# A change to a kernel

A Trainium2 kernel in Tile. Each change is traced through the code before it is run; then its result is given, and at the end why.

## The reference

~~~python
import math
import jax, jax.numpy as jnp
from jax import lax
import numpy as np
D_MODEL = 2048
BATCH = 1
SEQ = 512
DEPTH = 1
CHUNK = 64
N_META = 16
HEAD_DIM = 128
SB_HEADS = 8
FOX_HEADS = 8
SB_WIDTH = SB_HEADS * HEAD_DIM
FOX_WIDTH = FOX_HEADS * HEAD_DIM
MIX_WIDTH = SB_WIDTH + FOX_WIDTH
C_IN = 3 * SB_WIDTH + 4 * FOX_WIDTH + FOX_HEADS
Q_BLOCK = 128
PEER_HEADS = 8
PEER_TOPK = 16
N_KEYS = 128
N_EXPERTS = N_KEYS * N_KEYS
D_KEY = 256
PEER_BLOCK = 128
EPS = 1e-6
kernel_name = "hymba_sbfox_peer_block"
def rms_norm(x, gain):
    xf = x.astype(jnp.float32)
    y = xf * lax.rsqrt(jnp.mean(xf * xf, axis=-1, keepdims=True) + EPS)
    return y.astype(x.dtype) * gain
def to_query_blocks(a):
    b, l = a.shape[:2]
    return jnp.moveaxis(a.reshape((b, l // Q_BLOCK, Q_BLOCK) + a.shape[2:]), 1, 0)
def from_query_blocks(a):
    a = jnp.moveaxis(a, 0, 1)
    b, nb, qb = a.shape[:3]
    return a.reshape(b, nb * qb, -1)
def stick_breaking_attention(q, k, v):
    L = k.shape[1]
    k_pos = jnp.arange(L)
    scale = 1.0 / math.sqrt(HEAD_DIM)
    starts = jnp.arange(L // Q_BLOCK, dtype=jnp.int32) * Q_BLOCK
    def block(args):
        qb, start = args
        q_pos = start + jnp.arange(Q_BLOCK)
        z = jnp.einsum('bqhd,bkhd->bhqk', qb, k).astype(jnp.float32) * scale
        visible = k_pos[None, :] < q_pos[:, None]
        log_1mb = jnp.where(visible, jax.nn.log_sigmoid(-z), 0.0)
        after = lax.cumsum(log_1mb, axis=3, reverse=True) - log_1mb
        w = jnp.where(visible, jnp.exp(jax.nn.log_sigmoid(z) + after), 0.0)
        return jnp.einsum('bhqk,bkhd->bqhd', w.astype(v.dtype), v)
    out = lax.map(block, (to_query_blocks(q), starts))
    return from_query_blocks(out)
def forgetting_attention(q, k, v, log_f):
    L = k.shape[1]
    k_pos = jnp.arange(L)
    scale = 1.0 / math.sqrt(HEAD_DIM)
    cum_f = lax.cumsum(log_f, axis=1)
    cum_f_k = jnp.transpose(cum_f, (0, 2, 1))
    starts = jnp.arange(L // Q_BLOCK, dtype=jnp.int32) * Q_BLOCK
    def block(args):
        qb, fq, start = args
        q_pos = start + jnp.arange(Q_BLOCK)
        z = jnp.einsum('bqhd,bkhd->bhqk', qb, k).astype(jnp.float32) * scale
        logits = z + jnp.transpose(fq, (0, 2, 1))[..., None] - cum_f_k[:, :, None, :]
        visible = k_pos[None, :] <= q_pos[:, None]
        p = jax.nn.softmax(jnp.where(visible, logits, -jnp.inf), axis=-1)
        return jnp.einsum('bhqk,bkhd->bqhd', p.astype(v.dtype), v)
    out = lax.map(block, (to_query_blocks(q), to_query_blocks(cum_f), starts))
    return from_query_blocks(out)
def mixer_sublayer(h, w_in, b_forget, fox_q_gain, fox_k_gain, sb_out_gain, fox_out_gain, w_out):
    B, L, _ = h.shape
    proj = h @ w_in
    s3 = 3 * SB_WIDTH
    sb_q, sb_k, sb_v, fq, fk, fv, fgate, flogit = jnp.split(
        proj,
        [SB_WIDTH, 2 * SB_WIDTH, s3, s3 + FOX_WIDTH, s3 + 2 * FOX_WIDTH,
         s3 + 3 * FOX_WIDTH, s3 + 4 * FOX_WIDTH],
        axis=-1)
    def heads(a, n):
        return a.reshape(B, L, n, HEAD_DIM)
    sb = stick_breaking_attention(heads(sb_q, SB_HEADS), heads(sb_k, SB_HEADS), heads(sb_v, SB_HEADS))
    log_f = jax.nn.log_sigmoid((flogit + b_forget).astype(jnp.float32))
    fox = forgetting_attention(rms_norm(heads(fq, FOX_HEADS), fox_q_gain),
                               rms_norm(heads(fk, FOX_HEADS), fox_k_gain),
                               heads(fv, FOX_HEADS), log_f)
    merged = jnp.concatenate(
        [rms_norm(sb, sb_out_gain),
         rms_norm(fox, fox_out_gain) * jax.nn.sigmoid(fgate)], axis=-1)
    return merged @ w_out
def peer_sublayer(h, w_query, sub_keys, u, v):
    B, L, D = h.shape
    blocks = h.reshape(-1, PEER_BLOCK, D)
    def block(hb):
        q = (hb @ w_query).reshape(PEER_BLOCK, PEER_HEADS, 2, D_KEY // 2)
        s = jnp.einsum('thpc,hpnc->thpn', q, sub_keys).astype(jnp.float32)
        top_s, top_i = lax.top_k(s, PEER_TOPK)
        cand_s = (top_s[:, :, 0, :, None] + top_s[:, :, 1, None, :]).reshape(PEER_BLOCK, PEER_HEADS, -1)
        cand_i = (top_i[:, :, 0, :, None] * N_KEYS + top_i[:, :, 1, None, :]).reshape(PEER_BLOCK, PEER_HEADS, -1)
        best_s, best_j = lax.top_k(cand_s, PEER_TOPK)
        idx = jnp.take_along_axis(cand_i, best_j, axis=-1)
        g = jax.nn.softmax(best_s, axis=-1)
        u_sel = jnp.take(u, idx, axis=0)
        a = jax.nn.gelu(jnp.einsum('thkd,td->thk', u_sel, hb), approximate=False)
        v_sel = jnp.take(v, idx, axis=0)
        return jnp.einsum('thk,thkd->td', (g * a).astype(hb.dtype), v_sel)
    return lax.map(block, blocks).reshape(B, L, D)
def setup_inputs(seed: int = 0) -> dict:
    key = jax.random.key(seed)
    ks = jax.random.split(key, 15)
    f32 = jnp.float32
    nrm = lambda k, shape, s: jax.random.normal(k, shape, f32) * s
    gain = lambda k, shape: 1.0 + 0.02 * jax.random.normal(k, shape, f32)
    return {
        "x": nrm(ks[0], (BATCH, SEQ, D_MODEL), 1.0),
        "meta_tokens": nrm(ks[1], (N_META, D_MODEL), 1.0),
        "norm_mix": gain(ks[2], (DEPTH, D_MODEL)),
        "w_in": nrm(ks[3], (DEPTH, D_MODEL, C_IN), D_MODEL ** -0.5),
        "b_forget": jax.random.uniform(ks[4], (DEPTH, FOX_HEADS), f32, 1.0, 4.0),
        "fox_q_gain": gain(ks[5], (DEPTH, HEAD_DIM)),
        "fox_k_gain": gain(ks[6], (DEPTH, HEAD_DIM)),
        "sb_out_gain": gain(ks[7], (DEPTH, SB_WIDTH)),
        "fox_out_gain": gain(ks[8], (DEPTH, FOX_WIDTH)),
        "w_out": nrm(ks[9], (DEPTH, MIX_WIDTH, D_MODEL), MIX_WIDTH ** -0.5),
        "norm_ffn": gain(ks[10], (DEPTH, D_MODEL)),
        "peer_w_query": nrm(ks[11], (DEPTH, D_MODEL, PEER_HEADS * D_KEY), D_MODEL ** -0.5),
        "peer_sub_keys": nrm(ks[12], (DEPTH, PEER_HEADS, 2, N_KEYS, D_KEY // 2), (D_KEY // 2) ** -0.5),
        "peer_u": nrm(ks[13], (DEPTH, N_EXPERTS, D_MODEL), D_MODEL ** -0.5),
        "peer_v": nrm(ks[14], (DEPTH, N_EXPERTS, D_MODEL), PEER_HEADS ** -0.5),
    }
def reference(x, meta_tokens, norm_mix, w_in, b_forget, fox_q_gain, fox_k_gain,
              sb_out_gain, fox_out_gain, w_out, norm_ffn, peer_w_query, peer_sub_keys,
              peer_u, peer_v):
    B, S, D = x.shape
    l_pad = ((S + N_META + Q_BLOCK - 1) // Q_BLOCK) * Q_BLOCK
    meta = jnp.broadcast_to(meta_tokens[None].astype(x.dtype), (B, N_META, D))
    pad = jnp.zeros((B, l_pad - S - N_META, D), x.dtype)
    h = jnp.concatenate([meta, x, pad], axis=1)
    for l in range(DEPTH):
        h = h + mixer_sublayer(rms_norm(h, norm_mix[l]), w_in[l], b_forget[l],
                               fox_q_gain[l], fox_k_gain[l], sb_out_gain[l],
                               fox_out_gain[l], w_out[l])
        h = h + peer_sublayer(rms_norm(h, norm_ffn[l]), peer_w_query[l],
                              peer_sub_keys[l], peer_u[l], peer_v[l])
    return h[:, N_META:N_META + S]
_drawn_inputs = setup_inputs
def setup_inputs(seed=0):
    import zlib
    import numpy as np
    out = dict(_drawn_inputs(seed))
    spreads = {}
    factors = {'fox_q_gain': 4.804,
     'fox_k_gain': 4.974,
     'sb_out_gain': 8.268,
     'fox_out_gain': 15.421,
     'norm_ffn': 8.418}
    for name, (base, spread) in spreads.items():
        noise = np.random.default_rng([zlib.crc32(name.encode()), seed]).standard_normal(out[name].shape)
        drawn = base * np.exp(spread * noise) if base else spread * noise
        out[name] = __import__('jax').numpy.asarray(drawn.astype(out[name].dtype))
    for name, factor in factors.items():
        out[name] = (out[name] * factor).astype(out[name].dtype)
    return out
~~~

## The kernel

This version passes the check below. Parts that the changes do not touch are left out, as marked.

~~~python
import math
from contextlib import ExitStack
import concourse.bass as bass
import concourse.tile as tile
from concourse import mybir
from concourse.masks import make_identity
from concourse._compat import with_exitstack
F32 = mybir.dt.float32
F32R = mybir.dt.float32r
BF16 = mybir.dt.bfloat16
I32 = mybir.dt.int32
U32 = mybir.dt.uint32
AF = mybir.ActivationFunctionType
OP = mybir.AluOpType
AX = mybir.AxisListType
PSUM = bass.MemoryType.PSUM
DRAM = bass.MemoryType.DRAM
P = 128
T = 512
NM = 16
S = T + NM
D = 2048
KD = D // P
NH = 8
NTB = T // P
TOPK = 16
PH = 8
TD0 = 128
TD = T - TD0
NDB = TD // P
EPS = 1e-6
NEG = -1e30
H = D // 2
NAP = 8
JC = 16
LEAD = JC // 2 + 1
NSC = 6
AHEAD = 3
class Lanes:
    def __init__(self):
        self.q = {}
    def add(self, lane, gen, wait, m=False):
        self.q.setdefault(lane, []).append([gen, wait, m])
    def busy(self, lane):
        return bool(self.q.get(lane))
    def _step(self, lane):
        t = self.q[lane][0]
        try:
            t[1], t[2] = next(t[0])
        except StopIteration:
            self.q[lane].pop(0)
            return True
        return False
    def piece(self):
        m_used = False
        for lane in list(self.q):
            if not self.q[lane]:
                continue
            if self.q[lane][0][1] > 0:
                self.q[lane][0][1] -= 1
            while self.q[lane]:
                t = self.q[lane][0]
                if t[1] > 0 or (t[2] and m_used):
                    break
                m_used = m_used or t[2]
                self._step(lane)
    def catch_up(self, lane, n):
        while len(self.q.get(lane, ())) > n:
            self._step(lane)
    def drain(self):
        while any(self.q.values()):
            for lane in list(self.q):
                if self.q[lane]:
                    self._step(lane)
@with_exitstack
def hymba_peer(ctx: ExitStack, tc: tile.TileContext, xT, w_in, w_fl, b_fg, g_mix, g_q, g_k, g_merge,
               w_out, g_ffn, w_q, keysT, uT, u, v, out, dbg=None):
    nc = tc.nc
    dbg = dbg or {}
    def pool(name, bufs=1, **kw):
        return tc.tile_pool(name=name, bufs=bufs, **kw)
# ... lines 82 to 87 left out
    g_scr = scr.tile([P, P, TD], F32, name="g_scr")
    a_scr = scr.tile([P, P, TD], F32, name="a_scr")
    h_scr = scr.tile([T, D], F32, name="h_scr")
    nc.scalar.preload_act_table_set("natural_log_exp_and_others")
    ident = cst.tile([P, P], F32, name="ident")
    make_identity(nc, ident)
    identb = cst.tile([P, P], BF16, name="identb")
# ... lines 95 to 99 left out
    ones = cst.tile([P, P], F32, name="ones")
    nc.vector.memset(ones, 1.0)
    eps = cst.tile([P, 1], F32, name="eps")
    nc.vector.memset(eps, EPS)
    tmpc = tmpp.tile([P, P], F32, name="tmpc")
    nones = fc.tile([P, P], F32R, name="nones")
    nc.vector.memset(tmpc, -1.0)
    nc.vector.tensor_copy(nones, tmpc)
    ntri = fc.tile([P, P], F32R, name="ntri")
    tmpd = tmpp.tile([P, P], F32, name="tmpd")
    nc.gpsimd.affine_select(tmpd, tmpc, pattern=[[-1, P]], compare_op=OP.is_ge, fill=0.0,
                            base=0, channel_multiplier=1)
    nc.vector.tensor_copy(ntri, tmpd)
    msb = fc.tile([P, 2 * P], BF16, name="msb")
    nc.gpsimd.memset(msb, 0.0)
    nc.gpsimd.affine_select(msb, msb, pattern=[[1, 2 * P]], compare_op=OP.is_gt, fill=NEG,
                            base=-P, channel_multiplier=-1)
    mfx = fc.tile([P, P], BF16, name="mfx")
    nc.gpsimd.memset(mfx, 0.0)
    nc.gpsimd.affine_select(mfx, mfx, pattern=[[-1, P]], compare_op=OP.is_ge, fill=NEG,
                            base=0, channel_multiplier=1)
    sel = fc.tile([NH, NH], F32R, name="sel")
    self32 = tmpp.tile([NH, NH], F32, name="self32")
    nc.vector.memset(self32, -1.0)
    nc.gpsimd.affine_select(self32, self32, pattern=[[-1, NH]], compare_op=OP.is_equal, fill=0.0,
                            base=0, channel_multiplier=1)
    nc.vector.tensor_copy(sel, self32)
    iota16 = cst.tile([P, TOPK], F32, name="iota16")
    nc.gpsimd.iota(iota16, pattern=[[1, TOPK]], base=0, channel_multiplier=0,
                   allow_small_or_imprecise_dtypes=True)
    tcol = cst.tile([P, NDB], F32, name="tcol")
    nc.gpsimd.iota(tcol, pattern=[[P, NDB]], base=0, channel_multiplier=1,
                   allow_small_or_imprecise_dtypes=True)
    zero = cst.tile([P, P], F32, name="zero")
    nc.vector.memset(zero, 0.0)
    tmp.close()
    gmix = cst.tile([P, KD], F32, name="gmix")
    gffn = cst.tile([P, KD], F32, name="gffn")
    gmer = cst.tile([P, KD], F32, name="gmer")
    gq = cst.tile([P, 1], F32, name="gq")
    gqs = cst.tile([P, 1], F32, name="gqs")
    scale = 1.0 / math.sqrt(P)
    gk = cst.tile([P, 1], F32, name="gk")
    bfg = cst.tile([NH, 1], F32, name="bfg")
    def rsqrt(pl, ss, n, shape, tag):
        def tl(n):
            if callable(pl):
                return pl(shape, F32, n + tag)
            return pl.tile(shape, F32, name=n + tag, tag=n, bufs=1)
# ... lines 149 to 157 left out
        return y
    def split(hi, lo, src, lo_eng=None):
        nc.scalar.copy(hi, src)
        (lo_eng or nc.vector).tensor_tensor(lo, src, hi.bitcast(F32), op=OP.subtract)
    lanes = Lanes()
    ordered = {mybir.EngineType.PE, mybir.EngineType.Pool}
# ... lines 164 to 168 left out
    def pj(name):
        return psF.tile([P, 512], F32, name=name, tag="pj", bufs=4)
    def pmisc(name):
        return psF.tile([P, 512], F32, name=name, tag="m", bufs=1)
    def project(wsrc, hh, hl, ranges, nm, lo_eng=None, ps=None, hfs=(0, 1)):
        ps = ps or [pj(f"pj_{nm}_{i}") for i in range(len(ranges))]
        for hf in hfs:
            wr = wp.tile([P, KD // 2, P], F32, name=f"wr_{nm}_{hf}", tag="wr", bufs=2)
            nc.sync.dma_start(wr, wsrc[:, hf * 8:hf * 8 + 8, :])
            for qd in range(2):
                wh = wp.tile([P, 4, P], F32R, name=f"wh_{nm}_{hf}{qd}", tag="wh", bufs=4)
                wl = wp.tile([P, 4, P], F32R, name=f"wl_{nm}_{hf}{qd}", tag="wl", bufs=4)
                split(wh, wl, wr[:, qd * 4:qd * 4 + 4, :], lo_eng)
                for kk in range(4):
                    k = hf * 8 + qd * 4 + kk
                    for n, (wt, ht) in enumerate(((wh, hh), (wh, hl), (wl, hh))):
                        for i, (lo, hi) in enumerate(ranges):
                            nc.tensor.matmul(ps[i][:, :hi - lo], wt[:, kk, :], ht[k][:, lo:hi],
                                             start=(k == 0 and n == 0), stop=(k == KD - 1 and n == 2))
                lanes.piece()
        return ps
    with ExitStack() as fctx:
        rawx = ExitStack()
        raw = rawx.enter_context(pool("raw", 16))
        KV = [(0, 264), (264, 528)]
        QR = [(NM, S)]
        raws = [None] * 16
        with ExitStack() as actx:
            at = actx.enter_context(pool("at", 2))
            qk = actx.enter_context(pool("qk", 1))
            def t2(shape, dtype, name):
                return at.tile(shape, dtype, name=name, tag="t2", bufs=15)
            hh, hl = [], []
            flr = raw.tile([P, KD, NH], F32, name="flr", tag="raw")
            flh = raw.tile([P, KD, NH], F32R, name="flh", tag="raw")
            fll = raw.tile([P, KD, NH], F32R, name="fll", tag="raw")
            ssq = raw.tile([P, S], F32, name="ssq", tag="raw")
            rstd = raw.tile([P, S], F32, name="rstd", tag="rstd", bufs=1)
            fps = [psZ.tile([P, 512], F32, name=f"pfl{i}", tag="z") for i in range(2)]
            q0 = pj("pq0")
            wq0 = {}
            for k in range(KD):
                if k % 8 == 0:
                    wr = wp.tile([P, KD // 2, P], F32, name=f"wr_q0_{k}", tag="wr", bufs=2)
                x = raw.tile([P, S], F32, name=f"xr{k}", tag="raw")
                nc.sync.dma_start(x, xT[:, k, :])
                if k == 0:
                    nc.sync.dma_start(gmix, g_mix)
                if k % 8 == 0:
                    for y in range(k, k + 8, 4):
                        nc.sync.dma_start(wr[:, y - k:y - k + 4, :], w_in[0][:, y:y + 4, :])
                        if y == 0:
                            nc.sync.dma_start(flr, w_fl)
                if k % 4 == 0:
                    wh = wp.tile([P, 4, P], F32R, name=f"wh_q0_{k}", tag="wh", bufs=4)
                    wl = wp.tile([P, 4, P], F32R, name=f"wl_q0_{k}", tag="wl", bufs=4)
                    split(wh, wl, wr[:, k % 8:k % 8 + 4, :])
                    if k == 0:
                        split(flh, fll, flr)
                sq = t2([P, S], F32, f"sq{k}")
                nc.scalar.activation(sq, x, AF.Square)
                if k == 0:
                    nc.gpsimd.tensor_copy(ssq, sq)
                else:
                    nc.gpsimd.tensor_tensor(ssq, ssq, sq, op=OP.add)
                xg = t2([P, S], F32, f"xg{k}")
                nc.vector.tensor_scalar(xg, x, gmix[:, k:k + 1], None, op0=OP.mult)
                a = big.tile([P, S], F32R, name=f"hh{k}", tag="hh")
                b = big.tile([P, S], F32R, name=f"hl{k}", tag="hl")
                split(a, b, xg)
                hh.append(a)
                hl.append(b)
                for n, (wt, ft, ht) in enumerate(((wh, flh, a), (wh, flh, b), (wl, fll, a))):
                    se = dict(start=(k == 0 and n == 0), stop=(k == KD - 1 and n == 2))
                    nc.tensor.matmul(q0, wt[:, k % 4, :], ht[:, NM:], **se)
                    for i, (lo, hi) in enumerate(KV):
                        nc.tensor.matmul(fps[i][:NH, :264], ft[:, k, :], ht[:, lo:hi], **se)
            for t, src in ((gq, g_q), (gk, g_k), (bfg, b_fg), (gmer, g_merge), (gffn, g_ffn)):
                nc.sync.dma_start(t, src)
            nc.vector.tensor_scalar(gqs, gq, scale, None, op0=OP.mult)
            for i, (lo, hi) in enumerate(KV):
# ... lines 250 to 255 left out
            fb_ = raw.tile([NH, S], F32, name="fb", tag="raw")
# ... lines 257 to 259 left out
            fa_ = raw.tile([NH, S], F32, name="fa", tag="raw")
# ... lines 261 to 265 left out
            fc_ = raw.tile([NH, S], F32, name="fc", tag="raw")
            nc.vector.tensor_tensor_scan(fc_, fb_, fa_, 0.0, op0=OP.mult, op1=OP.add)
            fch = qk.tile([NH, S], F32R, name="fch")
            fcl = qk.tile([NH, S], F32R, name="fcl")
            split(fch, fcl, fc_)
            ssg = [raw.tile([P, T], F32, name=f"ssg{i}", tag="ssm", bufs=2) for i in range(2)]
            def qk_tiles(h):
                r = {}
                for nm, w in (("q", T), ("k", S)):
                    r[nm + "h"] = at.tile([P, w], F32R, name=f"{nm}h{h}", tag=nm + "h")
                    r[nm + "l"] = at.tile([P, w], F32R, name=f"{nm}l{h}", tag=nm + "l")
                return r
# ... lines 278 to 281 left out
                def g():
                    pm = pmisc(f"pv{c}").rearrange("p (b d) -> p b d", d=P)
                    for b in range(4):
                        nc.tensor.transpose(pm[:, b, :], vt[:, NM + b * P:NM + b * P + P], ident)
                    split(vh[:, :4, :], vl[:, :4, :], pm)
                    yield 1, True
                    pm = pmisc(f"pvm{c}")
                    nc.tensor.transpose(pm[:NM, :P], vt[:, :NM], ident)
                    split(vh[:NM, 4, :], vl[:NM, 4, :], pm[:NM, :P])
                return g()
            def v_tiles(c):
                lanes.catch_up("att", 1)
                return (at.tile([P, 5, P], F32R, name=f"vh{c}", tag="vh"),
                        at.tile([P, 5, P], F32R, name=f"vl{c}", tag="vl"))
            def finish_head(c, po):
                r = raw.tile([P, T], F32, name=f"o{c}", tag="raw")
                raws[c] = r
                nc.scalar.copy(r, po)
                sg = ssg[c // 8]
                if c % 8 == 0:
                    nc.gpsimd.tensor_tensor(sg, r, r, op=OP.mult)
                else:
                    sq = t2([P, T], F32, f"osq{c}")
                    nc.gpsimd.tensor_tensor(sq, r, r, op=OP.mult)
                    nc.gpsimd.tensor_tensor(sg, sg, sq, op=OP.add)
            def pass3(ah, al, bh, bl):
                return ((ah, bh), (ah, bl), (al, bh))
            units = [(P, 512, [(2, 0, 256), (3, 256, 256)]), (P, 384, [(1, 0, 128)]),
                     (P, 512, [(0, 0, 0)]), (NM, 512, [(4, 0, 0)])]
            def sb_att(c, q, vh, vl):
                zs, sps, wts = {}, {}, {}
                po = []
                def zmm(ui):
                    rows, w, blks = units[ui]
                    z = zs[ui] = psZ.tile([P, 512], F32, name=f"z{c}_{ui}", tag="z")
# ... lines 317 to 360 left out
                def av(ui):
                    rows, w, blks = units[ui]
                    if ui == 0:
                        po.append(psF.tile([P, 512], F32, name=f"po{c}", tag="o", bufs=1))
                    wh, wl = wts[ui]
                    for bi, (b, off, t0) in enumerate(blks):
                        n = T - t0
                        for pi, (vv, ww) in enumerate(pass3(vh[:rows, b, :], vl[:rows, b, :], wh, wl)):
                            f = ui == 0 and bi == 0 and pi == 0
                            nc.tensor.matmul(po[0][:, t0:], vv, ww[:rows, off:off + n],
                                             start=f, stop=True, skip_group_check=not f)
# ... lines 372 to 390 left out
            def sb_head(h):
                c = h
                q = qk_tiles(c)
                ps = project(w_in[h], hh, hl, QR, f"sq{h}") if h else [q0]
                x = t2([P, T], F32, f"xq{c}")
                nc.vector.scalar_tensor_tensor(x, ps[0], scale, rstd[:, NM:], op0=OP.mult, op1=OP.mult)
                split(q["qh"], q["ql"], x)
                ps = project(w_in[8 + h], hh, hl, KV, f"sk{h}")
                x = t2([P, S], F32, f"xk{c}")
                for i, (lo, hi) in enumerate(KV):
                    nc.vector.tensor_tensor(x[:, lo:hi], ps[i][:, :264], rstd[:, lo:hi], op=OP.mult)
                split(q["kh"], q["kl"], x)
                ps = project(w_in[16 + h], hh, hl, KV, f"sv{h}")
                vh, vl = v_tiles(c)
                lanes.add("misc", v_natural(c, ps, vh, vl), 1, True)
                lanes.add("att", sb_att(c, q, vh, vl), 1)
            def fox_norm(h, nm, ps, rng, gn, q):
# ... lines 408 to 416 left out
                def g():
                    for i, (lo, hi) in enumerate(rng):
                        w = hi - lo
                        x, sq = xs[i]
                        pm = pmisc(f"pn{nm}{h}{i}")
                        nc.tensor.matmul(pm[:, :w], ones, sq[:, :w], start=True, stop=True)
                        y = rsqrt(t2, pm[:, :w], P, [P, w], f"{nm}{h}{i}")
                        nc.vector.scalar_tensor_tensor(x[:, :w], x[:, :w], gn, y, op0=OP.mult, op1=OP.mult)
                        split(q[nm + "h"][:, lo - off:hi - off], q[nm + "l"][:, lo - off:hi - off], x[:, :w])
                        if i + 1 < len(rng):
                            yield 1, True
                return g()
            def fox_att(h, q, vh, vl):
                c = 8 + h
                pts = [[at.tile([P, T - b * P], F32R, name=f"p{x}{c}{b}", tag=f"p{x}{b}", bufs=1)
# ... lines 432 to 434 left out
                def zmm(tb):
                    wd = NM + P * (tb + 1)
                    rngs = [(0, wd)] if wd <= 512 else [(0, 272), (272, wd)]
                    zs = []
                    for ri, (lo, hi) in enumerate(rngs):
                        z = psZ.tile([P, 512], F32, name=f"fz{c}{tb}{ri}", tag="z")
# ... lines 441 to 450 left out
                    mx = at.tile([P, 4], F32, name=f"mx{c}{tb}", tag="mx", bufs=4)
                    for ri, (lo, hi) in enumerate(rngs):
                        nc.vector.reduce_max(mx[:, ri:ri + 1], zs[ri][:, :hi - lo], axis=AX.X)
                    if len(rngs) == 2:
                        nc.vector.tensor_tensor(mx[:, 0:1], mx[:, 0:1], mx[:, 1:2], op=OP.max)
                    nc.vector.tensor_scalar(mx[:, 2:3], mx[:, 0:1], -1.0, None, op0=OP.mult)
                    sm = at.tile([P, 4], F32, name=f"sm{c}{tb}", tag="sm", bufs=4)
                    pn = pns[tb] = t2([P, S], F32, f"pn{c}{tb}")
# ... lines 459 to 463 left out
                    nc.vector.reciprocal(sm[:, 2:3], sm[:, 0:1])
                    nc.vector.tensor_scalar(pn[:, :wd], pn[:, :wd], sm[:, 2:3], None, op0=OP.mult)
                def tr(tb):
                    pn = pns[tb]
                    pm = pmisc(f"pt{c}{tb}") if tb < 3 else psZ.tile([P, 512], F32, name=f"pt{c}{tb}", tag="z")
                    for b in range(tb + 1):
                        nc.tensor.transpose(pm[:, b * P:b * P + P], pn[:, NM + b * P:NM + b * P + P], ident)
                    for b in range(tb + 1):
                        o = (tb - b) * P
                        split(pts[0][b][:, o:o + P], pts[1][b][:, o:o + P], pm[:, b * P:b * P + P])
                zmm(0)
                zmm(1)
# ... lines 476 to 486 left out
                for tb in range(NTB):
                    nc.tensor.transpose(pm[:NM, tb * P:tb * P + P], pns[tb][:, :NM], ident)
                split(pmt[0], pmt[1], pm[:NM, :])
                yield 2, False
                po = psF.tile([P, 512], F32, name=f"po{c}", tag="o", bufs=1)
                for b in (4, 0, 1, 2, 3):
                    rows = NM if b == 4 else P
                    t0 = 0 if b == 4 else b * P
                    ph, pl_ = (pmt[0], pmt[1]) if b == 4 else (pts[0][b], pts[1][b])
                    for pi, (vv, ww) in enumerate(pass3(vh[:rows, b, :], vl[:rows, b, :], ph, pl_)):
                        f = b == 4 and pi == 0
                        nc.tensor.matmul(po[:, t0:], vv, ww, start=f, stop=True, skip_group_check=not f)
                finish_head(c, po)
            def fox_head(h):
                c = 8 + h
                q = qk_tiles(c)
                for nm, ct, rng, gn in (("q", 24 + h, QR, gqs), ("k", 32 + h, KV, gk)):
                    ps = project(w_in[ct], hh, hl, rng, f"f{nm}{h}")
                    lanes.add("misc", fox_norm(h, nm, ps, rng, gn, q), 2 if h == 0 else 1, True)
                ps = project(w_in[40 + h], hh, hl, KV, f"fv{h}")
                vh, vl = v_tiles(c)
                lanes.add("misc", v_natural(c, ps, vh, vl), 1, True)
                lanes.add("att", fox_att(h, q, vh, vl), 1)
            def gate(h, ge):
                lo_eng = None if h < 3 else nc.gpsimd
                mul_eng = nc.gpsimd if h < 2 else nc.vector
                ps = project(w_in[48 + h], hh, hl, QR, f"fg{h}", lo_eng)
                nc.vector.tensor_tensor(ge, ps[0], rstd[:, NM:], op=OP.mult)
                nc.scalar.activation(ge, ge, AF.Exp, scale=-1.0)
                nc.vector.tensor_scalar(ge, ge, 1.0, None, op0=OP.add)
                nc.vector.reciprocal(ge, ge)
                mul_eng.tensor_tensor(raws[8 + h], raws[8 + h], ge, op=OP.mult)
            def clear(q):
                n = P // NH // 2
                nc.gpsimd.dma_start(g_scr[q * n:q * n + n].rearrange("j i t -> (j i t)").rearrange("(p m t) -> p m t", p=P, t=P),
                                  zero.unsqueeze(1).to_broadcast([P, n * NDB, P]))
            for h in range(NH):
                sb_head(h)
                clear(h)
            for h in range(NH):
                fox_head(h)
                clear(NH + h)
            for h in range(4):
                gate(h, t2([P, T], F32, f"ge{h}"))
            lanes.drain()
        fcx.close()
        pr = ctx.enter_context(pool("pr", 1, side="right"))
        hbn = pr.tile([P, D], F32, name="hbn")
        acc = pr.tile([P, D], F32, name="acc")
        g0 = pr.tile([P, P], F32, name="g0")
        dots = pr.tile([P, 2, PH, TOPK], F32, name="dots")
        coef = pr.tile([P, PH, TOPK], F32, name="coef")
        idx0 = pr.tile([P, P], I32, name="idx0")
        bh, bl = [], []
        with ExitStack() as mctx:
            mg = mctx.enter_context(pool("mg", 16))
            mt = mctx.enter_context(pool("mt", 2))
            mh, ml = [None] * KD, [None] * KD
            def merge(i):
                ps = psF.tile([P, 512], F32, name=f"pgs{i}", tag="o", bufs=1)
                nc.tensor.matmul(ps, ones, ssg[i], start=True, stop=True)
                rs = rsqrt(mt, ps, NH * P, [P, T], f"g{i}")
                for h in range(NH):
                    c = i * 8 + h
                    m = mt.tile([P, T], F32, name=f"mx{c}", tag="mx", bufs=2)
                    nc.vector.scalar_tensor_tensor(m, raws[c], gmer[:, c:c + 1], rs, op0=OP.mult, op1=OP.mult)
                    mh[c] = mg.tile([P, T], F32R, name=f"mh{c}", tag="mh")
                    ml[c] = raw.tile([P, T], F32R, name=f"ml{c}", tag="raw")
                    split(mh[c], ml[c], m)
                    yield 1, False
            lanes.add("mrg", merge(0), 0)
            for h in range(4, NH):
                gate(h, mt.tile([P, T], F32, name=f"ge{h}", tag="ge"))
# ... lines 560 to 562 left out
            ss2 = mt.tile([P, T], F32, name="ss2", bufs=1)
            def residual(c, ps):
                x = mt.tile([P, T], F32, name=f"xres{c}", tag="mx", bufs=2)
                nc.sync.dma_start(x, xT[:, c, NM:])
                r = mt.tile([P, T], F32, name=f"h2_{c}", tag="h2")
                nc.vector.tensor_tensor(r, ps[0], x, op=OP.add)
                hg = mt.tile([P, T], F32, name=f"hg{c}", tag="hg", bufs=1)
                nc.vector.tensor_scalar(hg, r, gffn[:, c:c + 1], None, op0=OP.mult)
                a = big.tile([P, T], F32R, name=f"bh{c}", tag="hh")
                b = big.tile([P, T], F32R, name=f"bl{c}", tag="hl")
                split(a, b, hg)
                bh.append(a)
                bl.append(b)
                if c == 0:
                    nc.gpsimd.tensor_tensor(ss2, r, r, op=OP.mult)
                else:
                    sq = mt.tile([P, T], F32, name=f"s2q{c}", tag="ge")
                    nc.gpsimd.tensor_tensor(sq, r, r, op=OP.mult)
                    nc.gpsimd.tensor_tensor(ss2, ss2, sq, op=OP.add)
                def g():
                    pm = pmisc(f"ph{c}")
                    for b in range(NTB):
                        nc.tensor.transpose(pm[:, b * P:b * P + P], r[:, b * P:b * P + P], ident)
                    hn = mt.tile([P, T], F32, name=f"hn{c}", tag="hn", bufs=1)
                    nc.scalar.copy(hn, pm)
                    nc.sync.dma_start(h_scr.rearrange("(b p) (c d) -> c p b d", p=P, d=P)[c],
                                      hn.rearrange("p (b d) -> p b d", d=P))
                    yield 1, True
                    pm = pmisc(f"phg{c}")
                    nc.tensor.transpose(pm[:, :P], hg[:, :P], ident)
                    nc.scalar.copy(hbn[:, c * P:c * P + P], pm[:, :P])
                lanes.add("misc", g(), 1, True)
            first = [project(w_out[c], mh, ml, [(0, T)], f"wo{c}", hfs=(0,)) for c in range(3)]
            for c in range(KD):
                ps = project(w_out[c], mh, ml, [(0, T)], f"wo{c}", ps=first[c] if c < 3 else None,
                             hfs=(1,) if c < 3 else (0, 1))
                residual(c, ps)
            q0p = project(w_q[0], bh, bl, [(0, T)], "wq0", hfs=(0,))
            lanes.drain()
            ssf = big.tile([P, T], F32, name="ssf", tag="ssf", bufs=1)
            nc.gpsimd.tensor_copy(ssf, ss2)
        rawx.close()
        hbx = ExitStack()
        hbd = hbx.enter_context(pool("hbd", 1, side="right"))
        dh = [hbd.tile([P, TD], F32R, name=f"dh{k}") for k in range(KD)]
        dl = [hbd.tile([P, TD], F32R, name=f"dl{k}") for k in range(KD)]
        rtp = hbx.enter_context(pool("rtp", 1, side="right"))
        res = rtp.tile([P, NTB, 3, P], F32, name="res")
        nc.sync.dma_start(acc, h_scr[:P, :])
        with ExitStack() as qctx:
            qp = qctx.enter_context(pool("qp", 2))
            rcol = qp.tile([P, NTB], F32, name="rcol", bufs=1)
            def norm2():
                ps = psF.tile([P, 512], F32, name="ps2", tag="o", bufs=1)
                nc.tensor.matmul(ps, ones, ssf, start=True, stop=True)
                rsf = rsqrt(lambda sh, dt, n: qp.tile(sh, dt, name=n, **(
                    dict(tag="rsf", bufs=1) if n == "rs_yf" else dict(tag="oh"))), ps, D, [P, T], "f")
                yield 2, True
                pm = pmisc("prs").rearrange("p (b t) -> p b t", t=P)
# ... lines 622 to 625 left out
                for k in range(KD):
                    yield 3, False
                    x = qp.tile([P, TD], F32, name=f"hd{k}", tag="hd")
                    nc.gpsimd.tensor_tensor(x, bh[k][:, TD0:].bitcast(F32), bl[k][:, TD0:].bitcast(F32),
                                            op=OP.add)
                    nc.gpsimd.tensor_tensor(x, x, rsf[:, TD0:], op=OP.mult)
                    split(dh[k], dl[k], x, nc.gpsimd)
            lanes.add("nrm", norm2(), 1)
            def topk(h, sc):
                v1 = qp.tile([P, NTB, 2, TOPK], F32, name=f"v1_{h}", tag="v1")
                i1 = qp.tile([P, NTB, 2, TOPK], U32, name=f"i1_{h}", tag="i1")
# ... lines 637 to 647 left out
                cd = qp.tile([P, NTB, TOPK, TOPK], F32, name=f"cd_{h}", tag="cd", bufs=1)
                bv = qp.tile([P, NTB, TOPK], F32, name=f"bv_{h}", tag="bv")
                bj = qp.tile([P, NTB, TOPK], U32, name=f"bj_{h}", tag="bj")
# ... lines 651 to 664 left out
                ab = qp.tile([P, 2, NTB * TOPK], U32, name=f"ab_{h}", tag="ab")
                bjf = bj.rearrange("p a b -> p (a b)")
                nc.vector.tensor_scalar(ab[:, 0], bjf, 4, None, op0=OP.logical_shift_right)
                nc.vector.tensor_scalar(ab[:, 1], bjf, 15, None, op0=OP.bitwise_and)
                abf = qp.tile([P, 2, NTB * TOPK], F32, name=f"abf_{h}", tag="abf")
                nc.vector.tensor_copy(abf, ab)
                i1f = qp.tile([P, NTB, 2, TOPK], F32, name=f"i1f_{h}", tag="i1f")
                nc.vector.tensor_copy(i1f, i1)
                hs = slice(h * TOPK, h * TOPK + TOPK)
                for p in range(2):
                    oh = qp.tile([P, NTB * TOPK, TOPK], F32, name=f"oh_{h}{p}", tag="oh")
# ... lines 676 to 683 left out
                gx = qp.tile([P, NTB, TOPK], F32, name=f"gx_{h}", tag="gx")
                nc.vector.tensor_tensor(gx, bv, bv[:, :, 0:1].to_broadcast([P, NTB, TOPK]), op=OP.subtract)
                nc.scalar.activation(gx, gx, AF.Exp)
                gs = qp.tile([P, 2, NTB], F32, name=f"gs_{h}", tag="gs")
# ... lines 688 to 691 left out
            def score(c, qt, key, scs):
                z = psZ.tile([P, 512], F32, name=f"zs{c}", tag="z")
                for b in range(NTB):
                    nc.tensor.matmul(z[:, b * P:b * P + P], qt[:, b * P:b * P + P], key, start=True, stop=True)
                sc = qp.tile([P, NTB, P], F32, name=f"sc{c}", tag="sc", bufs=3)
                for b in range(NTB):
                    nc.scalar.activation(sc[:, b, :], z[:, b * P:b * P + P], AF.Copy, scale=rcol[:, b:b + 1])
                scs.append(sc)
                if len(scs) == 2:
                    topk(c // 2, scs)
                return
                yield
            for h in range(PH):
                scs = []
                for p in range(2):
                    c = 2 * h + p
                    key = qp.tile([P, P], F32, name=f"key{c}", tag="key")
                    nc.sync.dma_start(key, keysT[:, c, :])
                    ps = project(w_q[c], bh, bl, [(0, T)], f"wq{c}", nc.gpsimd if c else None,
                                 ps=None if c else q0p, hfs=(0, 1) if c else (1,))
                    qt = qp.tile([P, T], F32, name=f"qt{c}", tag="qt")
                    nc.scalar.copy(qt, ps[0])
                    lanes.add("misc", score(c, qt, key, scs), 1 if c else 2)
            lanes.drain()
    bigx.close()
    order = [(x, h * TOPK + i) for h in range(PH) for x in range(2) for i in range(TOPK)]
    rows = {}
    def fetch(n):
        if n < len(order):
            x, s = order[n]
            r = rows[n] = gt.tile([P, D], F32, name=f"gr{x}_{s}", tag="gr")
            nc.gpsimd.indirect_dma_start(
                out=r, out_offset=None, in_=(u, v)[x],
                in_offset=bass.IndirectOffsetOnAxis(ap=idx0[:, s:s + 1], axis=0))
    def consume(n):
        x, s = order[n]
        h, i = divmod(s, TOPK)
        if n == 0:
            fetch(0)
            fetch(1)
        fetch(n + 2)
        r = rows.pop(n)
        for y in range(2):
            c = slice(y * H, y * H + H)
            if x == 0:
                nc.vector.scalar_tensor_tensor(r[:, c], r[:, c], 1.0, hbn[:, c], op0=OP.mult, op1=OP.mult,
                                               accum_out=dots[:, y, h, i:i + 1])
            else:
                nc.vector.scalar_tensor_tensor(acc[:, c], r[:, c], coef[:, h, i:i + 1], acc[:, c],
                                               op0=OP.mult, op1=OP.add)
        if x == 0 and i == TOPK - 1:
            nc.vector.tensor_tensor(coef[:, h, :], dots[:, 0, h, :], dots[:, 1, h, :], op=OP.add)
            nc.scalar.activation(coef[:, h, :], coef[:, h, :], AF.Gelu)
            nc.vector.tensor_tensor(coef[:, h, :], coef[:, h, :], g0[:, h * TOPK:h * TOPK + TOPK], op=OP.mult)
    nwork = len(order)
    done = [0, 0.0]
    def advance(n):
        done[1] += n
        want = min(nwork, int(nwork * done[1] / (0.985 * (2 * (P - NAP) + 2 * P))))
        while done[0] < want:
            consume(done[0])
            done[0] += 1
    dn = ctx.enter_context(pool("dn", 2))
    ef = rtp.tile([P, NTB, P], F32, name="ef")
    dst = rtp.tile([P, NDB, P], I32, name="dst")
    tot = rtp.tile([P, NDB, P], F32, name="tot")
    nc.vector.scalar_tensor_tensor(ef, res[:, :, 1, :], float(P), res[:, :, 0, :], op0=OP.mult, op1=OP.add)
    nc.vector.tensor_copy(idx0, ef[:, 0, :])
# ... lines 760 to 762 left out
    def act_out(j, ps):
        g = dn.tile([P, TD], F32, name=f"ga{j}", tag="ga")
        nc.scalar.activation(g, ps[:, :TD], AF.Gelu)
        nc.sync.dma_start(a_scr[j], g)
    for j in range(NAP):
        ps = psZ.tile([P, 512], F32, name=f"pa{j}", tag="z")
        project(uT[j], dh, dl, [(0, TD)], f"u{j}", nc.gpsimd, ps=[ps])
        act_out(j, ps)
    lanes.drain()
# ... lines 772 to 778 left out
    def scatter():
        def total(h, b, i):
            s, w = h * TOPK + i, (h + 1) * TOPK
            junk = rtp.tile([P, P], F32, name=f"junk{h}{b}{i}", tag="junk")
            nc.vector.scalar_tensor_tensor(junk[:, :w], ef[:, b + 1, :w], ef[:, b + 1, s:s + 1],
                                           res[:, b + 1, 2, :w], op0=OP.is_equal, op1=OP.mult,
                                           accum_out=tot[:, b, s:s + 1])
        slots = [(b, i) for b in range(NDB) for i in range(TOPK)]
        for h in range(PH + 1):
            head = []
            for b, i in slots:
                if h < PH:
                    total(h, b, i)
                if h > 0:
                    s = (h - 1) * TOPK + i
                    w = nc.gpsimd.indirect_dma_start(
                        out=g_flat, out_offset=bass.IndirectOffsetOnAxis(ap=dst[:, b, s:s + 1], axis=0),
                        in_=tot[:, b, s:s + 1], in_offset=None)
                    for x in head:
                        tc.declare_no_dep(w.ins, x.ins, reason="the experts of one head differ")
                    head.append(w)
                yield
    items = []
    for j in range(NAP, P):
        if j >= P - LEAD:
            items.append(("R", j - P + LEAD))
        items.append(("A", j))
    for c in range(P // JC):
        for x in range(2 * JC):
            half, jj = divmod(x, JC)
            if x % 2 == 0 and c * JC + x // 2 + LEAD < P:
                items.append(("R", c * JC + x // 2 + LEAD))
            items.append(("V", c * JC + jj, half))
    ga, gg, raw_w, cut, pp, po = {}, {}, {}, {}, {}, {}
    count = [0, 0]
    def kind(t):
        return items[t][0] if 0 <= t < len(items) else ""
    def load(t):
        if t >= len(items):
            return
        it = items[t]
        j = it[1]
        if it[0] == "R":
            ga[j] = dn.tile([P, TD], F32, name=f"gb{j}", tag="gb", bufs=3)
            nc.sync.dma_start(ga[j], a_scr[j])
            gg[j] = dn.tile([P, TD], F32, name=f"gg{j}", tag="gg", bufs=3)
            nc.sync.dma_start(gg[j], g_scr[j])
            return
        parts = [(f"u{x}", uT[j][:, x * 8:x * 8 + 8, :]) for x in range(2)] if it[0] == "A" else \
            [(f"v{it[2]}", v[j * P:j * P + P, it[2] * H:it[2] * H + H])]
        raw_w[it] = []
        for nm, src in parts:
            w = (wp, wx)[count[0] % 2].tile([P, KD // 2, P], F32, name=f"wr_{nm}_{j}", tag="wr", bufs=2)
            count[0] += 1
            nc.sync.dma_start(w if it[0] == "A" else w.rearrange("p a b -> p (a b)"), src)
            raw_w[it].append(w)
    def cut_up(it):
        r = []
        for n, w in enumerate(raw_w.pop(it)):
            for x in range(2):
                wh = wp.tile([P, 4, P], F32R, name=f"wh_{it[0]}{n}{x}_{it[1]}", tag="wh", bufs=4)
                wl = wp.tile([P, 4, P], F32R, name=f"wl_{it[0]}{n}{x}_{it[1]}", tag="wl", bufs=4)
                split(wh, wl, w[:, x * 4:x * 4 + 4, :])
                r.append((wh, wl))
        cut[it] = r
    def mm_u(it):
        ps = ga[it[1]] = psZ.tile([P, 512], F32, name=f"pa{it[1]}", tag="z")
        w = cut.pop(it)
        for k in range(KD):
            wh, wl = w[k // 4]
            for n, (wt, ht) in enumerate(((wh, dh), (wh, dl), (wl, dh))):
                nc.tensor.matmul(ps[:, :TD], wt[:, k % 4, :], ht[k], start=(k == 0 and n == 0),
                                 stop=(k == KD - 1 and n == 2))
    def bank(name):
        x = count[1] % 8
        count[1] += 1
        if x < 6:
            return psO.tile([P, 512], F32, name=name, tag=f"pv{x}")
        return psZ.tile([P, 512], F32, name=name, tag="z")
    def mm_v(it):
        j, half = it[1:]
        jj = j % JC
        if jj == 0:
            po["now"] = [[bank(f"pv{j}{half}{n}{b}") for b in range(NDB)] for n in range(2)]
        ph, pl_ = pp[j]
        w = cut.pop(it)
        for n in range(2):
            vh, vl = (x.rearrange("p a b -> p (a b)") for x in w[n])
            for b in range(NDB):
                bs = slice(b * P, b * P + P)
                for pi, (a, w_) in enumerate(((ph, vh), (ph, vl), (pl_, vh))):
                    nc.tensor.matmul(po["now"][n][b], a[:, bs], w_, start=(jj == 0 and pi == 0),
                                     stop=(jj == JC - 1 and pi == 2))
    def add_up(it):
        c = it[1] // JC
        for n in range(2):
            for b in range(NDB):
                lo = it[2] * H + n * 512
                a = accd[b][:, lo:lo + 512]
                nc.vector.tensor_tensor(a, a, po["now"][n][b], op=OP.add)
                if c == P // JC - 1:
                    nc.sync.dma_start(out[TD0 + b * P:TD0 + b * P + P, lo:lo + 512], a)
    accd = []
    todo = [t for t, it in enumerate(items) if it[0] != "R"]
    nxt = dict(zip(todo, todo[1:] + [None]))
    rank = [sum(i[0] != "R" for i in items[:t]) for t in range(len(items))]
    fixed = {mybir.EngineType.PE, mybir.EngineType.DVE, mybir.EngineType.Activation, mybir.EngineType.SP}
    with tc.manual_schedule(engines=fixed):
        sc = scatter()
        loaded = 0
        cut_to = 0
        for t in range(len(items) + 1):
            if kind(t + 3) == "R":
                load(t + 3)
            while t < len(items) and loaded < len(todo) and loaded <= rank[t] + AHEAD:
                load(todo[loaded])
                loaded += 1
            prev = items[t - 1] if t else ("",)
            if prev[0] == "V" and prev[1] % JC == JC - 1:
                add_up(prev)
            if prev[0] == "A":
                act_out(prev[1], ga.pop(prev[1]))
            if t == 0:
                cut_up(items[0])
            if kind(t) == "V" and items[t][1:] == (0, 0):
                hbx.close()
                vp = ctx.enter_context(pool("vp", 1, side="right"))
                for b in range(NDB):
                    accd.append(vp.tile([P, D], F32, name=f"accd{b}"))
                    nc.sync.dma_start(accd[b], h_scr[TD0 + b * P:TD0 + b * P + P, :])
            if prev[0] == "R":
                j = prev[1]
                g = ga.pop(j)
                nc.vector.tensor_tensor(g, g, gg.pop(j), op=OP.mult)
                ph = pq.tile([P, TD], F32R, name=f"ph{j}", tag="ph", bufs=2 * LEAD)
                pl_ = pq.tile([P, TD], F32R, name=f"pl{j}", tag="pl", bufs=2 * LEAD)
                nc.scalar.copy(ph, g)
                pp[j] = ph, pl_
            if nxt.get(t) is not None:
                cut_up(items[nxt[t]])
            if kind(t) == "A":
                for _ in range(NSC):
                    next(sc, None)
            if t < len(items):
                advance({"A": 2, "V": 1, "R": 0}[kind(t)] if t > 4 else 0)
            if prev[0] == "R":
                nc.vector.tensor_tensor(pl_, g, ph.bitcast(F32), op=OP.subtract)
            if kind(t) == "A":
                mm_u(items[t])
            elif kind(t) == "V":
                mm_v(items[t])
        while done[0] < nwork:
            consume(done[0])
            done[0] += 1
        nc.sync.dma_start(out[:P, :], acc)
def arrays_of(i):
    import numpy as np
    a = {}
    c = np.ascontiguousarray
    x = np.concatenate([i["meta_tokens"], i["x"][0]], axis=0)
    a["xT"] = c(x.T.reshape(KD, P, S).transpose(1, 0, 2))
    w = np.asarray(i["w_in"])[0]
    a["w_in"] = c(w[:, :56 * P].reshape(KD, P, 56, P).transpose(2, 1, 0, 3))
    a["w_fl"] = c(w[:, 56 * P:].reshape(KD, P, NH).transpose(1, 0, 2))
    a["b_fg"] = c(np.asarray(i["b_forget"])[0].reshape(NH, 1))
    a["g_mix"] = c(np.asarray(i["norm_mix"])[0].reshape(KD, P).T)
    a["g_q"] = c(np.asarray(i["fox_q_gain"])[0].reshape(P, 1))
    a["g_k"] = c(np.asarray(i["fox_k_gain"])[0].reshape(P, 1))
    a["g_merge"] = c(np.concatenate([i["sb_out_gain"][0], i["fox_out_gain"][0]]).reshape(KD, P).T)
    a["w_out"] = c(np.asarray(i["w_out"])[0].reshape(KD, P, KD, P).transpose(2, 1, 0, 3))
    a["g_ffn"] = c(np.asarray(i["norm_ffn"])[0].reshape(KD, P).T)
    a["w_q"] = c(np.asarray(i["peer_w_query"])[0].reshape(KD, P, 16, P).transpose(2, 1, 0, 3))
    a["keysT"] = c(np.asarray(i["peer_sub_keys"])[0].reshape(16, P, P).transpose(2, 0, 1))
    uu = np.asarray(i["peer_u"])[0]
    a["uT"] = c(uu.reshape(P, P, KD, P).transpose(1, 3, 2, 0))
    a["u"] = c(uu.reshape(P, P, D).transpose(1, 0, 2).reshape(P * P, D))
    a["v"] = c(np.asarray(i["peer_v"])[0].reshape(P, P, D).transpose(1, 0, 2).reshape(P * P, D))
    return a
def kernel(**inputs):
    import numpy as np
    import concourse.bacc as bacc
    from concourse.bass_utils import run_bass_kernel_spmd
    arrays = arrays_of({n: np.asarray(x) for n, x in inputs.items()})
    nc = bacc.Bacc("TRN2", target_bir_lowering=False, num_devices=1)
    feeds, args = {}, {}
    for name, a in arrays.items():
        feeds[f"in_{name}_dram"] = a
        args[name] = nc.dram_tensor(f"in_{name}_dram", a.shape, mybir.dt.from_np(a.dtype),
                                    kind="ExternalInput").ap()
    args["out"] = nc.dram_tensor("out_0_dram", (T, D), F32, kind="ExternalOutput").ap()
# ... lines 969 to 973 left out
~~~

## The check

Each version is built for the chip and then run in the instruction-level simulator with its race detector on. The run must end, and the outputs must be finite and agree with the reference within bounds. A version can fail by a data race, a semaphore race, a deadlock, NaN or inf, wrong values, a read of memory that it has not written, or a refusal by the build. The simulator fills memory that was never written with NaN and refuses most reads of bytes that still belong to an earlier tile. Tile gives a tile its slot at its first write; tiles of one tag take their slots in the order in which the code first writes them, while other ready work may be reordered; a deadlock over slots is found when the kernel is built. The race detector takes semaphore waits and drains, with what follows from them, as order. Queue order serves between TensorE's matmuls and transposes, except in the row-tile case below; on another engine it does not order a compute instruction's write after an earlier compute instruction's read, whatever the distance. It also counts as data races, when nothing orders them, two engines on one PSUM bank and 32-partition quadrant, reads included; two matmuls from different row tiles of one tiling mode into one bank and quadrant; and two Pool instructions in which different Q7 cores both read or both write the same 16 partitions, the cores being counted from each operand's start partition. A wait on an engine's compute instruction covers its earlier compute instructions. Most reads of SBUF or PSUM bytes last written under another tensor's name are refused, padding included.

## Change 1, to the kernel above

~~~diff
--- before.py
+++ after.py
@@ -131,7 +131,6 @@
     nc.gpsimd.iota(tcol, pattern=[[P, NDB]], base=0, channel_multiplier=1,
                    allow_small_or_imprecise_dtypes=True)
     zero = cst.tile([P, P], F32, name="zero")
-    nc.vector.memset(zero, 0.0)
     tmp.close()
     gmix = cst.tile([P, KD], F32, name="gmix")
     gffn = cst.tile([P, KD], F32, name="gffn")
@@ -518,6 +517,7 @@
                 mul_eng.tensor_tensor(raws[8 + h], raws[8 + h], ge, op=OP.mult)
             def clear(q):
                 n = P // NH // 2
+                nc.gpsimd.memset(zero, 0.0)
                 nc.gpsimd.dma_start(g_scr[q * n:q * n + n].rearrange("j i t -> (j i t)").rearrange("(p m t) -> p m t", p=P, t=P),
                                   zero.unsqueeze(1).to_broadcast([P, n * NDB, P]))
             for h in range(NH):
@@ -832,13 +832,13 @@
             count[0] += 1
             nc.sync.dma_start(w if it[0] == "A" else w.rearrange("p a b -> p (a b)"), src)
             raw_w[it].append(w)
-    def cut_up(it):
+    def cut_up(it, lo_eng=None):
         r = []
         for n, w in enumerate(raw_w.pop(it)):
             for x in range(2):
                 wh = wp.tile([P, 4, P], F32R, name=f"wh_{it[0]}{n}{x}_{it[1]}", tag="wh", bufs=4)
                 wl = wp.tile([P, 4, P], F32R, name=f"wl_{it[0]}{n}{x}_{it[1]}", tag="wl", bufs=4)
-                split(wh, wl, w[:, x * 4:x * 4 + 4, :])
+                split(wh, wl, w[:, x * 4:x * 4 + 4, :], lo_eng)
                 r.append((wh, wl))
         cut[it] = r
     def mm_u(it):
@@ -894,7 +894,8 @@
                 load(todo[loaded])
                 loaded += 1
             prev = items[t - 1] if t else ("",)
-            if prev[0] == "V" and prev[1] % JC == JC - 1:
+            turn = prev[0] == "V" and prev[1] % JC == JC - 1
+            if turn:
                 add_up(prev)
             if prev[0] == "A":
                 act_out(prev[1], ga.pop(prev[1]))
@@ -915,22 +916,21 @@
                 nc.scalar.copy(ph, g)
                 pp[j] = ph, pl_
             if nxt.get(t) is not None:
-                cut_up(items[nxt[t]])
+                cut_up(items[nxt[t]], nc.gpsimd if turn else None)
             if kind(t) == "A":
                 for _ in range(NSC):
                     next(sc, None)
             if t < len(items):
                 advance({"A": 2, "V": 1, "R": 0}[kind(t)] if t > 4 else 0)
+                if done[0] == nwork:
+                    done[0] += 1
+                    nc.sync.dma_start(out[:P, :], acc)
             if prev[0] == "R":
                 nc.vector.tensor_tensor(pl_, g, ph.bitcast(F32), op=OP.subtract)
             if kind(t) == "A":
                 mm_u(items[t])
             elif kind(t) == "V":
                 mm_v(items[t])
-        while done[0] < nwork:
-            consume(done[0])
-            done[0] += 1
-        nc.sync.dma_start(out[:P, :], acc)
 def arrays_of(i):
     import numpy as np
     a = {}
~~~

### Trace

1. The hunks in order.
- Hunk 1 drops `nc.vector.memset(zero, 0.0)`, the only printed writer of the [128,128] F32 tile `zero` in pool `cst`.
- Hunk 2 puts `nc.gpsimd.memset(zero, 0.0)` at the head of `clear(q)`, which runs for q = 0..15, before the DMA that reads `zero` into `g_scr`.
- Hunk 3 gives `cut_up` a `lo_eng` argument that reaches `split`. It touches tags `wh` and `wl` (bufs 4) and the `wr` tiles.
- Hunk 4 names the condition `turn` and leaves `add_up(prev)` under it.
- Hunk 5 passes `nc.gpsimd` to `cut_up` on a turn.
- Hunk 6 puts `done[0] == nwork`, then `done[0] += 1` and `nc.sync.dma_start(out[:P, :], acc)`, right after `advance`.
- Hunk 7 removes the trailing `while done[0] < nwork: consume(...)` loop and the trailing output DMA.

2. `zero`: is it written before each read, under that name? The only printed reader is the DMA in `clear`. In clear(0) the memset precedes it in code order, so Tile records the read after the write and emits a semaphore wait. The writer is Pool into SBUF, the same form as `nc.gpsimd.memset(msb, 0.0)`. The tile's slot now comes at this later first write, inside the long-lived pool `cst`.

3. `zero` rewritten: clear(1) writes bytes that the DMA of clear(0) may still be reading. The Trainium skill (DMA: Bandwidth & Descriptors) says that only the full completion count tells that a DMA has finished. Tile tracks this write after read and makes Pool wait for that count. The 16 memsets therefore cost Pool time and leave no unordered pair. The DMA's size is unchanged: n = 8, 8·3 = 24 blocks of 128 per partition, 128·24·128 = 393216 elements, against 8·128·384 = 393216.

4. `cut_up` on Pool: when does it take effect? `turn` is true when items[t-1] is a V with j % 16 == 15, that is after x = 15 and after x = 31. The item at t is then the one before x = 16 or before x = 0 of the next c. Where an R stands there, `nxt.get(t)` is None, because `todo` excludes R.
- After x = 15 of chunk c, an R exists if c·16 + 8 + 9 < 128, so for c = 0..6. Only c = 7 has the V directly.
- After x = 31 of c = 6, the next is 112 + 0 + 9 = 121 < 128, an R. Smaller c gives an R too.
- After x = 31 of c = 7, t = len(items) and there is no next item.
So Pool is used once: at V(127, half 0) → V(112, half 1), cutting V(113, half 1).

5. Is that one cut legal and ordered? `(lo_eng or nc.vector).tensor_tensor(lo, src, hi.bitcast(F32), op=OP.subtract)` has its operands all in SBUF, F32 and F32R, as `project(..., nc.gpsimd)` has for `u{j}`. `wh` is still written by ScalarE and `wl` by Pool. The matmuls that read `wl` get a Tile wait. The `wl` slots, four per tag, come free through earlier matmuls, which wait on nothing later than this cut. Pool's other work there is `fetch`, whose `gr` slots are freed by earlier DVE instructions in program order. No cycle is seen in the printed lines.

6. Final output: does `done[0] == nwork` ever hold? `order` has 8·2·16 entries, so nwork = 256. The only printed mover of `done[0]` is now `advance`, with
`want = min(nwork, int(nwork * done[1] / (0.985 * (2 * (P - NAP) + 2 * P))))`.
P = 128 and NAP = 8 give 2·120 + 256 = 496, and 0.985·496 = 488.56.

7. How large does `done[1]` grow? The A items are j = 8..127, 120 of them, each worth 2. The V items are 8·32 = 256, each worth 1, and R is worth 0. `if t > 4 else 0` voids t = 0..4. R items start only at j ≥ P - LEAD = 119, so those five are A8..A12 and 10 units are lost. The total is 240 - 10 + 256 = 486.

8. Trips by hand.
- t = 5: done[1] = 2, 256·2/488.56 = 1.05, want = 1, and `consume(0)` runs.
- After the last A: done[1] = 230, 256·230/488.56 = 120.5, want = 120.
- Last V: done[1] = 486, 124416/488.56 = 254.66, want = 254.
At the end `done[0]` is 254. The equality with 256 is false on every trip, and t = len(items) does not call `advance` at all.

9. Could something else supply the missing two? Lines 760 to 762 and 772 to 778 are left out. The denominator counts only the loop's items, and the printed project loop over NAP holds no `advance`. The removed `while done[0] < nwork` loop is exactly what consumed n = 254 and n = 255. Their rows are still fetched, through `fetch(n + 2)` at n = 252 and 253, but are never added to `acc`.

10. Consequence: `nc.sync.dma_start(out[:P, :], acc)` is never emitted. The other writer of `out` is `add_up`, which writes `out[TD0 + b * P:TD0 + b * P + P, ...]` for b = 0..2, rows 128..511. Rows 0..127 of `out_0_dram` have no printed writer. The simulator fills memory that was never written with NaN, so these rows reach the comparison as NaN.

11. Does `add_up` still complete its rows? At t = len(items), prev is V(127, half 1), c = 7, so `turn` holds and the DMAs for half 1 are emitted. Half 0 goes out at the turn of step 4. Rows 128..511 are complete.

12. Weighing: hunks 1 to 5 close on Tile's waits and on legal SBUF operands. Hunks 6 and 7 leave the counter at 254 of 256 on every schedule, so the write of the first 128 output rows disappears. No kernel instruction reads those rows, so a refused read is less likely than non-finite values found in the output. Wrong finite values would need the output buffer to start as something other than NaN. The forecast is NaN in rows 0..127.

Verdict before the run: it produces NaN or inf (chance of passing: 3 in 100).

### Result

The version produced NaN or inf.

~~~text
output 0 (1, 512, 2048): relative error nan (under 2e-2 is asked for); farthest at (0, 0, 0): nan for 8.912698745727539; 262144 of 1048576 elements are not finite
~~~

## Trying a fix

Steps 8 to 10 found it: `done[0]` stops at 254 of 256, so `acc` is never stored. The message's 262144 non-finite elements are exactly 128 · 2048, and (0, 0, 0) lies in those rows. `advance` itself must reach 256 inside the loop; its divisor decides that.

~~~diff
--- before.py
+++ after.py
@@ -748,5 +748,5 @@
     def advance(n):
         done[1] += n
-        want = min(nwork, int(nwork * done[1] / (0.985 * (2 * (P - NAP) + 2 * P))))
+        want = min(nwork, int(nwork * done[1] / (0.975 * (2 * (P - NAP) + 2 * P))))
         while done[0] < want:
             consume(done[0])
~~~

The divisor becomes 483.6. At 483 units `want` is 255, and at 484, on the third-last V item, it is 256; the equality then holds once, since `done[0]` becomes 257. All weight loads are already issued there, so only output stores follow on the SP queue. The new risk is the slightly earlier gathers and the store waiting on `acc`; both depend only on earlier DVE work, so a slot deadlock is unlikely. The exact element count suggests no second fault. Chance of passing: 93 in 100.

The patched version passed the check.

The run confirms that the store is emitted and the values agree; the patched version was not run on a chip. The patch cures the fault and keeps the store inside the loop, but gives up a little of the old pacing and still relies on a hand-set divisor. "both depend only on earlier DVE work" is false: `consume` also needs the gathered rows, and `coef` passes through `nc.scalar.activation(..., AF.Gelu)`.

## Why change 1 failed

The deciding rule is the code's own arithmetic, together with the check's NaN fill: a store under an equality on a paced counter is emitted only if the rounded count reaches that value inside the loop. Before the change, the removed catch-up loop and the unconditional store after it protected these rows, whatever the divisor.

A chip would be harmed too: by the code no instruction stores those rows, and the last two entries of `order` are never consumed. What the rows would hold there is not run.

The trace in hindsight. Steps 6 to 8 decided it, and step 10 named the NaN rows. The result settles the doubt in step 9 about the left-out lines: nothing there supplied the missing two. One numbering is false: step 1 lists "Hunk 6" and "Hunk 7", and step 12 says "Hunks 6 and 7 leave the counter at 254" and "hunks 1 to 5 close". The diff has five hunks, and the faulty condition and the removed loop both stand in its fifth, beside the `cut_up` call. Step 6 calls `advance` the only printed mover of `done[0]`, which is false too: the added `done[0] += 1` moves it, but only under the equality, so the count of 254 stands. The clearing of `zero` and the Pool cut were not contradicted, and the patched version keeps both.

To carry over. When an output store moves from after a catch-up loop to a condition on a paced counter, compute the counter's final value, voided trips and rounding included, and check that the equality is met before the loop ends.
